# A change to a kernel

A Trainium2 kernel in raw Bass. Each change is traced through the code before it is run; then its result is given, and at the end why.

## The inputs

From the reference program:

~~~python
D_MODEL = 1024
BATCH = 1
SEQ = 256
DEPTH = 2
CTX_LEN = 256
GRID_W = 64
N_MIXERS = 2
EXPAND = 2
D_INNER = EXPAND * D_MODEL
MLSTM_HEADS = 4
MLSTM_HEAD_DIM = D_INNER // MLSTM_HEADS
CHUNK = 64
CONV_K = 3
FOURIER_GROUPS = 8
FOURIER_GROUP_DIM = D_INNER // FOURIER_GROUPS
N_MLSTM_LAYERS = (DEPTH + 1) // 2
N_FOURIER_LAYERS = DEPTH // 2
LAST_MLSTM = ((DEPTH - 1) // N_MIXERS) * N_MIXERS
EPS = 1e-6
H = MLSTM_HEADS
DH = MLSTM_HEAD_DIM
N_EVEN = (DEPTH + 1) // 2
N_ODD = DEPTH // 2
D_A = D_MODEL // 2
A_CONV = 3
D_B = D_MODEL // 2
POOL_WINDOWS = (2, 4, 8, 16)
POOL_GROUPS = len(POOL_WINDOWS)
POOL_GC = D_B // POOL_GROUPS
EV_IN = 3 * D_A + D_B
EV_MIX = D_A + D_B
D_C = D_MODEL // 2
HEAD_DIM = 64
H_C = D_C // HEAD_DIM
Q_BLOCK = 128
D_D = D_MODEL // 2
D_CONV = 31
OD_IN = 3 * D_C + H_C + 2 * D_D
OD_MIX = D_C + D_D
D_FF = int(math.ceil((8 * D_MODEL / 3) / 256) * 256)
ALPHA = (2.0 * DEPTH) ** 0.25
BETA = (8.0 * DEPTH) ** -0.25
LN_EPS = 1e-5
def setup_inputs(seed=0):
    out = dict(first_inputs(seed))
    for name, value in second_inputs(seed + 1).items():
        if name != "x":
            out[name + "_2"] = value
    return out
def setup_inputs(seed=0):
    import zlib
    import numpy as np
    out = dict(_drawn_inputs(seed))
    spreads = {}
    factors = {'m_conv_b': 2.893,
     'm_b_i': 21.848,
     'od_forget_b_2': 39.488,
     'od_dw_b_2': 8.0,
     'od_cn_g_2': 6.015,
     'od_cn_b_2': 21.749}
    for name, (base, spread) in spreads.items():
        noise = np.random.default_rng([zlib.crc32(name.encode()), seed]).standard_normal(out[name].shape)
        drawn = base * np.exp(spread * noise) if base else spread * noise
        out[name] = __import__('jax').numpy.asarray(drawn.astype(out[name].dtype))
    for name, factor in factors.items():
        out[name] = (out[name] * factor).astype(out[name].dtype)
    return out
~~~

## The kernel

This version passes the check below. Parts that the changes do not touch are left out, as marked.

~~~python
from contextlib import ExitStack
import numpy as np
import concourse.bass as bass
from concourse import mybir
F32 = mybir.dt.float32
F32R = mybir.dt.float32r
ALU = mybir.AluOpType
ACT = mybir.ActivationFunctionType
AX = mybir.AxisListType
P = 128
D = 1024
KD = D // P
SEQ = 256
CTX = 256
TOK = CTX + SEQ
E = 2048
KE = E // P
HEADS = 4
DH = E // HEADS
HC = DH // P
# ... lines 21 to 40 left out
UNROLL = 4
# ... lines 42 to 44 left out
N_ADA0, N_XM, N_QK, N_OZ, N_ADA1, N_MOUT = 8, 8, 8, 16, 16, 8
# ... lines 46 to 50 left out
for _name, _n in (("xm", N_XM), ("qk", N_QK), ("oz", N_OZ), ("mout", N_MOUT),
# ... lines 52 to 58 left out
ODIN_BLOCKS = (0, 1, 2, 3, 4, 6, 5, 7, 8, 9)
def block_of(q):
    if STARTS["oz"] <= q < STARTS["mout"]:
        t = q - STARTS["oz"]
        q = STARTS["oz"] + 2 * (t // 4) + t % 2 + N_OZ // 2 * (t % 4 // 2)
# ... lines 64 to 97 left out
def since(kind, name):
    total = 0
    for other, (n, centred, split, keep) in NORMS.items():
# ... lines 101 to 103 left out
        total += {"mean": centred, "centred": centred * n, "var": 1, "root": 1, "hi": split * n,
# ... lines 105 to 109 left out
    def step(self, ins):
        ins.then_inc(self.sem, 1)
        self.n += 1
# ... lines 113 to 120 left out
def program(nc, w_in, x_in, ctx_in, vec_in, vec2_in, cst_in, dft_in, fsel_in, row_in, out):
    with ExitStack() as ctx:
        sems = {}
        def S(name):
            if name not in sems:
                sems[name] = ctx.enter_context(nc.semaphore(name))
            return sems[name]
        def tensors(stack):
            return lambda name, shape, dtype=F32: stack.enter_context(nc.sbuf_tensor(name, list(shape), dtype))
# ... lines 130 to 141 left out
        ones_h = sb("ones_h", (P, P))
        ones = sb("ones", (P, P))
        modl = sb("modl", (P, 6 * KD, 2))
        scl = sb("scl", (P, 3 * KD))
        eps = sb("eps", (P, 2))
        rstd = sb("rstd", (P, TOK))
        warm = sb("warm", (P, 1))
        def one_place(name, shape, *others):
            out = []
            for n, (nm, sh, dt) in enumerate((*others, (name, shape, F32))):
                stack = first if n == len(others) else ExitStack()
                out.append(tensors(stack)(nm, sh, dt))
                if stack is not first:
                    stack.close()
            return out
        first = ExitStack()
        sa = tensors(first)
        both_stack = ExitStack()
        h = tensors(both_stack)("h", (P, 2, 2, KD, SEQ), F32R)
        both_stack.close()
        hc, hl = h[:, 0], h[:, 1]
        head_hi, room = one_place("room", (P, KE, CTX), ("head_hi", (P, KE * CTX), F32R))
        sa("hl_room", (P, KE, SEQ))
        xsplit, y_hi, o_sb = one_place("o_sb", (P, KE, SEQ), ("xsplit", (P, 2, HC, TOK), F32R),
                                       ("y_hi", (P, KE, SEQ), F32R))
        ada_room, head_lo, wexp2 = one_place("wexp", (P, 2, 2, 4, SEQ), ("ada_room", (P, KE, SEQ), F32),
                                             ("head_lo", (P, KE * SEQ), F32R))
        y_rest, V = one_place("V", (P, HC + KE, TOK), ("y_rest", (P, HC + KE, TOK), F32R))
# ... lines 170 to 176 stand in the diff
        def head_parts(a, tail):
            x2 = a[:, 0:HC * TOK].rearrange("p (k j) -> p k j", j=TOK)
            q = a[:, HC * TOK:HC * (TOK + QG)].rearrange("p (k j) -> p k j", j=QG)
            r = a[:, HC * (TOK + QG):HC * (TOK + QG) + (HC - 1) * SEQ].rearrange("p (k j) -> p k j", j=SEQ)
            return x2, q, [r[:, k, :] for k in range(HC - 1)] + [tail]
        (x2_hi, q_hi, r_hi), (x2_lo, q_lo, r_lo) = head_parts(head_hi, tail_hi), head_parts(head_lo, tail_lo[:, :])
        def conv_parts(hd):
            return (x2_hi, x2_lo) if hd % 2 else (xsplit[:, 0], xsplit[:, 1])
        gcol = sa("gcol", (P, 2, 4, HEADS))
        fold = sa("fold", (P, 32))
        gate_fold = sa("gate_fold", (P, 16))
        wexp = [wexp2[:, b] for b in range(2)]
        def ada_home(n):
            if n < 4:
                flat = (o_sb, ada_room)[n // 2][:, 8 * (n % 2):8 * (n % 2) + 8, :]
            elif n < 7:
                flat = V[:, 4 * (n - 2):4 * (n - 2) + 4, :]
            else:
                flat = xconv[:, KD:KD + 4, :]
            return flat.rearrange("p a b -> p (a b)")
        gates = V[:, KE + 2, :]
        em = [V[:, KE + 2 + n, :].rearrange("p (d j) -> p d j", d=2) for n in range(2)]
        z_sb = [V[:, KE + n, :].rearrange("p (b j) -> p b j", b=2) for n in range(2)]
        def y_lo(c):
            return y_rest[:, HC * (c // HC) + c % HC // 2, (c % 2) * SEQ:(c % 2 + 1) * SEQ]
        scores = xconv[:, :, 0:CTX].rearrange("p (h t) j -> p h t j", h=HEADS)
        def work(n):
            return room[:, 4 * n:4 * n + 4, :]
# ... lines 205 to 246 left out
        ps = ctx.enter_context(nc.psum_tensor("ps", [P, 8, 512], F32))
# ... lines 248 to 277 left out
        def _(sp):
# ... lines 279 to 282 left out
            def load_ada(a):
# ... lines 284 to 288 left out
                at = a if a < N_ADA0 else a + STARTS["mout"]
                sp.dma_start(ada_home(n), w_in[at]).then_inc(ada_loaded[n], 16)
# ... lines 291 to 329 left out
        def _(pe):
            mm = nc.tensor.matmul
# ... lines 332 to 336 left out
            def walk(n, q0, body):
                for t in range(min(n, UNROLL)):
                    slot(q0, body, t, t)
                at = UNROLL
                if n // UNROLL > 2:
# ... lines 342 to 344 left out
                    at = n // UNROLL * UNROLL
                for t in range(at, n):
                    slot(q0, body, t, t)
            def triple(dst, w, x, start, stop):
                (w_h, w_l), (x_h, x_l) = w, x
                mm(dst, w_h, x_h, start=start, stop=False, skip_group_check=True)
                mm(dst, w_h, x_l, start=False, stop=False, skip_group_check=True)
                return mm(dst, w_l, x_h, start=False, stop=stop, skip_group_check=True)
# ... lines 353 to 365 left out
            def column_sum(dst, weight, src, n, ready, done, before=0):
                for k in range(n):
                    if ready is not None:
                        pe.wait_ge(ready, before + k + 1)
                    last = mm(dst, weight, src(k), start=(k == 0), stop=(k == n - 1))
                last.then_inc(done, 1)
            pe.wait_ge(S("silc_ready"), 1)
            def ada_rows(a):
# ... lines 374 to 377 left out
                at, count = (a - N_ADA0, N_ADA1) if late else (a, N_ADA0)
                for j in range(2):
                    for g in range(4):
                        last = mm(ps[32 * g:32 * g + 32, 5 + late, 0:SEQ],
                                  silc[:, 4 * j + g, 30 - 2 * at:62 - 2 * at], w[:, 4 * j + g, :],
                                  start=(at == 0 and j == 0), stop=(at == count - 1 and j == 1),
                                  skip_group_check=True)
                last.then_inc(S("ada_done"), 1)
            def ada_turn(late):
# ... lines 387 to 390 left out
                for b in range(2):
                    col = (4 * N_ADA0 if late else 0) + n * b
                    last = mm(ps[:, 4, col:col + n], arow[:, b * P:(b + 1) * P], fold[:, 0:n],
                              start=True, stop=True)
                last.then_inc(S("ada_turned"), 1)
            for a in range(N_ADA0):
                ada_rows(a)
                if a == 2:
                    pe.wait_ge(S("ones_ready"), 3)
                    column_sum(ps[:, 7, :], ones_d[:, :], lambda k: V[:, k, :], KD, S("squares_0"),
# ... lines 401 to 459 left out
            def query_gates(hd):
# ... lines 461 to 463 left out
                for e in range(HC):
                    last = mm(ps[32 * e:32 * e + 32, 2, :], vcol("gate_w", (HC * hd + e) * 16, 32),
                              V[:, HC * hd + e, :], start=True, stop=True, skip_group_check=True)
                last.then_inc(S("query_gates_done"), 1)
            def queries_to_tokens(hd):
                pe.wait_ge(S("lo_ready"), 2 * (STARTS["qk"] + 2 * hd + 1) + 2)
                pe.wait_ge(S("query_gates_moved"), hd + 1)
                for d in range(HC):
                    mm(ps[:, 3 + d, SEQ:QG], rstd[:, d * P:(d + 1) * P], fold[:, 0:16],
                       start=True, stop=False, skip_group_check=True)
# ... lines 474 to 494 left out
            def gates_of(hd):
                for d in range(HC):
                    mm(ps[32 * d:32 * d + 32, 7, :], conv_gates[:, d, :, :], xconv[:, HC * hd + d, :],
                       start=(hd == 0), stop=False, skip_group_check=True)
                for e in range(HC):
                    g = (e + 1) % HC
                    n = 32 if g else 16
                    last = mm(ps[32 * g:32 * g + n, 7, :], vcol("gate_w", (2 * KE + HC * hd + e) * 16, n),
                              V[:, HC + HC * hd + e, :], start=False, stop=(hd == HEADS - 1), skip_group_check=True)
# ... lines 504 to 523 left out
            for g in range(4):
                last = mm(ps[0:4, g, :], gate_fold[:, 4 * g:4 * g + 4], gates, start=True, stop=True)
# ... lines 526 to 536 left out
            def mout_half(t, half):
                c = 2 * t + half
                if t == 0 and half == 0:
                    pe.wait_ge(S("oz_moved"), N_OZ)
# ... lines 541 to 543 left out
                for m in range(KD):
                    last = triple(acc[:, m, :], [w[:, t % 2, half, m * P:(m + 1) * P] for w in deep_tiles],
                                  (y_hi[:, c, :], y_lo(c)), c == 0 and m % 2 == 0, half == 1)
                    if t == N_MOUT - 1 and half == 1 and m in (1, 3, 5):
                        last.then_inc(S("bank_summed"), 1)
                last.then_inc(S("slot_done") if half else S("half_used"), 1)
            def halves(a, z):
                for n in range(a, z):
                    if n < 2 * N_OZ:
                        oz_half(n // 2, n % 2)
                    else:
                        mout_half((n - 2 * N_OZ) // 2, n % 2)
            def columns():
                pe.wait_ge(S("g_ready"), 1)
                pe.wait_ge(S("scores_moved"), HEADS)
                for d in range(2):
                    for t in range(4):
                        last = nc.tensor.transpose(ps[:, 4, (d * 4 + t) * 4:(d * 4 + t) * 4 + 4],
                                                   grow(d)[:, 0, t // 2, (t % 2) * P:(t % 2 + 1) * P],
                                                   ident[0:HEADS, 0:HEADS])
                last.then_inc(S("gcol_done"), 1)
            def spread(hd):
                if hd:
                    pe.wait_ge(S("diag_ready"), hd)
                    pe.wait_ge(S("wexp_ready"), hd)
                else:
                    pe.wait_ge(S("floor_ready"), 1)
                sel = cc("select", hd * P, (hd + 1) * P)
                mm(ps[:, 0, :], sel, room[:, 4:6, :], start=True, stop=True)
                mm(ps[:, 1, :], sel, room[:, 6:8, :], start=True, stop=True).then_inc(S("spread_done"), 1)
            def denominators(hd):
# ... lines 575 to 582 stand in the diff
                    pe.wait_ge(S("gcol_ready"), 1)
                if hd:
                    pe.wait_ge(S("heads_moved"), hd)
                for e in range(HC):
                    for t in range(4):
                        last = mm(ps[:, (4 if hd < HEADS - 1 else 0) + e // 2, (e % 2) * SEQ:(e % 2 + 1) * SEQ],
                                  V[:, HC * hd + t, e * P:(e + 1) * P], scores[:, hd, t, :],
                                  start=(t == 0), stop=(t == 3))
                last.then_inc(S("values_done"), 1)
            def head_mean(hd):
                pe.wait_ge(S("heads_moved"), hd + 1)
                if hd:
                    pe.wait_ge(S("head_root"), hd)
                column_sum(ps[:, 3, 0:SEQ], ones_h[:, :], lambda k: work(2 * (hd % 2))[:, k, :], HC, None,
# ... lines 597 to 604 stand in the diff
            spread(0)
            halves(8, 11)
# ... lines 607 to 621 stand in the diff
                               S("norm_mean"), since("in", name))
                column_sum(var_ps, weight[:, :], lambda k: sqs[:, k, :], n, S("norm_squares"),
                           S("norm_var"), since("squares", name))
            def grouped_sum(src, ready, before, part):
                for j in range(2):
                    for g in range(4):
                        pe.wait_ge(ready, before + 4 * j + g + 1)
                        last = mm(ps[32 * g:32 * g + 32, 2, part * SEQ:(part + 1) * SEQ], ones_d[:, 0:32],
                                  src[:, 4 * j + g, :], start=(j == 0), stop=(j == 1), skip_group_check=True)
                last.then_inc(S("norm_part"), 1)
            def fold_groups(name, part, dst, done):
                pe.wait_ge(S("ones_ready"), 4)
                pe.wait_ge(S("norm_part_moved"), since("part", name) + NORMS[name][1] * part + 1)
                mm(dst, ones[:, :], gate[:, part, :], start=True, stop=True).then_inc(done, 1)
            def centring(name):
                grouped_sum(X, S("norm_in"), since("in", name), 0)
                fold_groups(name, 0, raw_mean, S("norm_mean"))
            def raw_project(n, name, norm, moved, before=0, last_slot=None, cols=SEQ + 2):
                def body(t, u, s, half):
                    fixed = isinstance(t, int)
                    bank = PAIRS[3 if fixed and t == N_FFI - 1 else u]
                    if half == 0:
                        if not fixed or t >= 4:
                            pe.wait_ge(moved, t + (before - 3 + 2 * (fixed and t == N_FFI - 1)))
                        if fixed and t == 1:
                            grouped_sum(sq, S("norm_squares"), since("squares", norm), 1)
                        if fixed and t == 3:
                            pe.wait_ge(S("norm_root"), since("root", norm) + 1)
# ... lines 650 to 692 left out
            def pool_map():
                pe.wait_ge(S("evin_moved"), N_EVIN - 2)
                for g in range(KH):
                    pe.wait_ge(S("pooled_ready"), g + 1)
                    last = mm(ps[:, 4 + g // 2, (g % 2) * SEQ:(g % 2 + 1) * SEQ], pool_w[:, g, :], h2[:, g, :],
# ... lines 698 to 708 left out
            def forget():
                pe.wait_ge(S("norm_out"), since("out", "ffn0") + KD)
                for k in range(KD):
                    last = mm(ps[0:FH, 4, 0:SEQ], forget_w[:, k, :], X[:, k, :], start=(k == 0),
# ... lines 713 to 732 left out
            def logits(hd):
# ... lines 734 to 736 left out
                for t in range(2):
                    n, at = P * (t + 1), t * SEQ
                    mm(ps[:, bank, at:at + n], U[:, hd, t * P:(t + 1) * P], U[:, FH + hd, 0:n],
                       start=True, stop=False, skip_group_check=True)
                    last = mm(ps[:, bank, at + n - P:at + n], ident, cc("mask_b"), start=False, stop=True,
                              skip_group_check=True)
# ... lines 743 to 752 left out
            def attend(hd):
# ... lines 754 to 759 left out
                at = SEQ * b
                mm(ps[:, c % 2, at:at + SEQ], vtok[:, 0, c * P:(c + 1) * P], probT[:, b, 0, :],
                   start=True, stop=False, skip_group_check=True)
                mm(ps[:, c % 2, at + P:at + SEQ], vtok[:, 1, c * P:(c + 1) * P], probT[:, b, 1, P:SEQ],
                   start=False, stop=True, skip_group_check=True).then_inc(S("attn_done"), 1)
# ... lines 765 to 782 left out
            def mixed_slot(t):
                def body(t, u, s, half):
                    c = (KH + 2 * t + half) % (2 * KH)
                    if t == 0 and half == 1:
# ... lines 787 to 790 left out
                        column_sum(conv_mean, ones_h[:, :], lambda k: acc31[:, k, :], KH, S("norm_in"),
# ... lines 792 to 808 left out
            column_sum(conv_var, ones_h[:, :], lambda k: sq[:, k, :], KH, S("norm_squares"),
# ... lines 810 to 815 left out
        def _(act):
            do = nc.scalar.activation
            chain = Chain(act, S("act_order"))
            def hi(q, i=0, per=0, halves=(0, 1)):
# ... lines 820 to 822 left out
                for half in halves:
# ... lines 824 to 826 left out
                    do(w_hi[:, q % 2, part], ring[:, q % RING, part], ACT.Copy).then_inc(S("hi_ready"), 1)
            def load_root():
                chain.join()
                chain.step(do(warm[:, :], eps[:, 0:1], ACT.Sqrt))
            def units(n, name, body=None):
# ... lines 832 to 841 left out
                at = UNROLL
                if n // UNROLL > 2:
# ... lines 844 to 846 left out
                    at = (n // UNROLL - 1) * UNROLL
                for t in range(at, n):
# ... lines 849 to 855 left out
            do(silc[:, :, 30:32], vcol("c", 0, 2 * KD).rearrange("p (k t) -> p k t", t=2), ACT.Silu)\
                .then_inc(S("silc_ready"), 1)
            def move_rows(late):
# ... lines 859 to 861 left out
                do(arow[:, :], ps[:, 5 + late, 0:SEQ], ACT.Copy).then_inc(S("ada_moved"), 1)
# ... lines 863 to 869 left out
            do(rstd[:, :], ps[:, 7, :], ACT.Sqrt, bias=eps[:, 0:1]).then_inc(S("root_0"), 1)
# ... lines 871 to 873 left out
            for k in range(KD):
                if k == 4:
                    hi(STARTS["xm"] + 1)
                for t, col, dst in ((0, 1, hc), (1, 0, hl)):
                    act.wait_ge(S("rooted_0"), 2 * t + k // 4 + 1)
                    do(dst[:, 0, k, :], V[:, k, t * CTX:t * CTX + SEQ], ACT.Identity,
                       bias=modl[:, k, col:col + 1], scale=scl[:, t * KD + k:t * KD + k + 1])\
# ... lines 881 to 883 left out
            def move_xm(i, u):
                act.wait_ge(S("slot_done"), i * 2 + (STARTS["xm"] + u + 1))
                for b in range(2):
                    do(V[:, i * 4 + (HC + 2 * u + b), :], ps[:, 2 * u + b, :], ACT.Copy)\
# ... lines 888 to 898 left out
            def round_head(hd):
# ... lines 900 to 903 left out
                for k in range(HC):
                    act.wait_ge(S("xconv_ready"), HC * hd + k + 1)
                    do(conv_parts(hd)[0][:, k, :], xconv[:, HC * hd + k, :], ACT.Copy).then_inc(S("xc_rounded"), 1)
# ... lines 907 to 919 left out
            for hd in range(HEADS):
# ... lines 921 to 925 left out
                for e in range(HC):
                    act.wait_ge(S("queries_turned"), 4 * hd + e + 1)
                    do(V[:, HC * hd + e, :], ps[:, TQ_BANKS[e], :], ACT.Copy).then_inc(S("queries_turned_moved"), 1)
                for e in range(HC):
                    act.wait_ge(S("keys_turned"), 4 * hd + e + 1)
                    ins = do(head_tiles[0][:, 1, e, :], ps[:, TK_BANKS[e], :], ACT.Copy)
                    if e % 2:
                        ins.then_inc(S("hi_ready"), 1)
                do(q_hi[:, :, SEQ:], key_gate_weights(hd), ACT.Copy, scale=DH ** -0.5)\
                    .then_inc(S("key_gates_rounded"), 1)
                act.wait_ge(S("query_gates_done"), hd + 1)
                do(rstd[:, :], ps[:, 2, :], ACT.Copy).then_inc(S("query_gates_moved"), 1)
                for b in range(2):
# ... lines 939 to 942 left out
                    do(q_hi[:, 2 * b:2 * b + 2, 0:SEQ], ps[:, b, :].rearrange("p (e j) -> p e j", e=2), ACT.Copy,
                       scale=DH ** -0.5).then_inc(S("qk_rounded"), 1)
# ... lines 945 to 949 left out
                for d in range(HC):
# ... lines 951 to 954 left out
                    do(r_hi[d], ps[:, 3 + d, 0:SEQ], ACT.Copy).then_inc(S("qk_rounded"), 1)
                if hd == HEADS - 1:
                    hi(STARTS["qk"] + 2 * hd + 3)
                for t in range(4):
                    act.wait_ge(S("v_turned"), 4 * hd + t + 1)
                    do(V[:, HC * hd + t, :], ps[:, t, :], ACT.Copy).then_inc(S("v_moved"), 1)
            def softplus_of_minus(x, t, ready, done):
# ... lines 962 to 964 left out
                chain.step(do(t, t, ACT.Exp, scale=-1.0))
                chain.join()
                do(t, t, ACT.Ln, bias=1.0).then_inc(done, 1)
# ... lines 968 to 977 left out
            def next_slot(t):
                hi(STARTS["oz"] + t + 2)
                if t < N_OZ:
                    move_oz(t)
            def weigh(hd):
                w = wexp[hd % 2]
                act.wait_ge(S("spread_done"), hd + 1)
                if hd >= 2:
                    act.wait_ge(S("probs_ready"), hd - 1)
                else:
                    act.wait_ge(S("gcol_ready"), 1)
                    act.wait_ge(S("wexp_clear"), 4)
                chain.step(do(em[hd % 2], ps[:, 1, :].rearrange("p (d j) -> p d j", d=2), ACT.Copy))
                act.wait_ge(S("diag_ready"), hd + 1)
                for d, t, lo, hi in ((0, 0, 0, SEQ), (0, 1, 0, SEQ), (0, 2, P, SEQ),
                                     (1, 0, 0, SEQ), (1, 1, 0, SEQ), (1, 3, 0, P)):
                    chain.step(do(w[:, d, t, lo:hi], ps[:, 0, d * SEQ + lo:d * SEQ + hi], ACT.Exp,
                                  bias=gcol[:, d, t, hd:hd + 1]))
                for n, (d, t, lo) in enumerate(((0, 2, 0), (0, 3, P), (1, 2, 0), (1, 3, P))):
                    last = do(w[:, d, t, lo:lo + P], w[:, d, t, lo:lo + P], ACT.Exp)
                    if n < 3:
                        chain.step(last)
                last.then_inc(S("wexp_ready"), 1)
            def move_values(hd):
                act.wait_ge(S("values_done"), hd + 1)
                if hd >= 2:
                    act.wait_ge(S("y_ready"), hd - 1)
                at = 4 if hd < HEADS - 1 else 0
                do(work(2 * (hd % 2)), ps[:, at:at + 2, :].rearrange("p b (c j) -> p (b c) j", c=2), ACT.Copy)\
                    .then_inc(S("heads_moved"), 1)
            def squares(hd):
                act.wait_ge(S("head_centred"), hd + 1)
# ... lines 1010 to 1020 stand in the diff
                do(y_hi[:, HC * hd:HC * hd + HC, :], work(2 * (hd % 2)), ACT.Copy).then_inc(S("y_rounded"), 1)
            for t in range(3):
                next_slot(t)
            act.wait_ge(S("m_ready"), 1)
            do(grow(3)[:, 0], grow(3)[:, 0], ACT.Exp, scale=-1.0).then_inc(S("floor_ready"), 1)
            next_slot(3)
# ... lines 1027 to 1033 stand in the diff
                move_values(n)
                if n:
# ... lines 1036 to 1043 stand in the diff
                   ACT.Copy).then_inc(S("shift_hi"), 1)
            for t in range(N_OZ + 2, N_OZ + N_MOUT - 1):
                next_slot(t)
            act.wait_ge(S("y_ready"), HEADS)
            round_shift(modl[:, 3 * KD:4 * KD, 0])
            load_root()
            hi(STARTS["fin"] + 1, halves=(0,))
            def norm(name, bias, n=KD, src=X, centred=True, split=True, keep=True):
                for k in range(n):
                    kind = "centred" if centred else "in"
                    act.wait_ge(S(f"norm_{kind}"), since(kind, name) + k + 1)
                    do(sq[:, k, :], src[:, k, :], ACT.Square).then_inc(S("norm_squares"), 1)
                act.wait_ge(S("norm_var"), since("var", name) + 1)
                e = 1 if centred else 0
                do(rstd[:, 0:SEQ], var_ps, ACT.Sqrt, bias=eps[:, e:e + 1]).then_inc(S("norm_root"), 1)
                def shift(dst, k, done):
                    act.wait_ge(S("norm_scaled"), since("scaled", name) + k + 1)
                    if bias is None:
                        do(dst[:, k, :], sq[:, k, :], ACT.Copy).then_inc(done, 1)
                    else:
                        do(dst[:, k, :], sq[:, k, :], ACT.Identity, bias=bias(k)).then_inc(done, 1)
                if split:
                    for k in range(n):
                        shift(x_hi, k, S("norm_hi"))
                if keep:
                    for k in range(n):
                        shift(X, k, S("norm_out"))
            def split_raw(name, stage, gain):
                centred = NORMS[name][1]
                if centred:
                    hi(STARTS[stage] + 1, halves=(1,))
                    act.wait_ge(S("norm_part"), since("part", name) + 1)
                    do(gate[:, 0, :], ps[:, 2, 0:SEQ], ACT.Copy).then_inc(S("norm_part_moved"), 1)
                kind = "centred" if centred else "in"
                for k in range(KD):
                    act.wait_ge(S(f"norm_{kind}"), since(kind, name) + k + 1)
                    do(x_hi[:, k, :], X[:, k, :], ACT.Copy, scale=gain(k)).then_inc(S("norm_hi"), 1)
                    do(sq[:, k, :], X[:, k, :], ACT.Square).then_inc(S("norm_squares"), 1)
                if not centred:
                    hi(STARTS[stage] + 1, halves=(1,))
                act.wait_ge(S("norm_part"), since("part", name) + centred + 1)
                do(gate[:, 1, :], ps[:, 2, SEQ:2 * SEQ], ACT.Copy).then_inc(S("norm_part_moved"), 1)
            def raw_root(name):
                act.wait_ge(S("norm_var"), since("var", name) + 1)
                e = 1 if NORMS[name][1] else 0
                do(rstd[:, 0:SEQ], raw_var, ACT.Sqrt, bias=eps[:, e:e + 1]).then_inc(S("norm_root"), 1)
            split_raw("rms1", "fin", lambda k: scl[:, 2 * KD + k:2 * KD + k + 1])
            def move_fin(t, u):
# ... lines 1092 to 1098 left out
                for b in range(2):
                    if t < 8:
                        last = do(g_hi[:, 2 * t + b, :], product[t % 2][:, b, :], ACT.Identity,
                                  bias=shift_of[:, u, b:b + 1])
                    else:
                        last = do(zf[:, 2 * (t - 8) + b, :], product[t % 2][:, b, :], ACT.Silu,
                                  bias=shift_of[:, u, b:b + 1])
# ... lines 1106 to 1108 left out
            for t in range(N_FIN):
                hi(STARTS["fin"] + t + 2)
                move_fin(t, t % 4)
                if t == 9:
                    act.wait_ge(S("dft_ready"), 16)
                    do(dft_parts[0], dft[:, :, :], ACT.Copy).then_inc(S("dft_rounded"), 1)
            for g in range(GROUPS):
                if g >= 2:
                    act.wait_ge(S("f_done"), g - 1)
                for n in range(2):
                    act.wait_ge(S("pq_done"), 2 * g + n + 1)
                    do(pq[0][:, g % 2, n, :], ps[:, 2 * (g % 2) + n, 0:DFT_C], ACT.Copy).then_inc(S("pq_rounded"), 1)
# ... lines 1121 to 1128 left out
            def feed_forward(l):
                name = f"mix{l}"
                split_raw(name, f"ffi{l}", lambda k: vcol(f"mix_g{l}", k))
                def gating(t, u):
# ... lines 1133 to 1138 left out
                    do(gate[:, u % 2, :], product[u % 2][:, 0, :], ACT.Silu, bias=shift_of[:, u, 0:1])\
                        .then_inc(S("gate_ready"), 1)
                    if fixed and 16 <= t < 20:
                        for k in range(2 * t - 32, 2 * t - 30):
                            act.wait_ge(S("norm_scaled"), since("scaled", name) + k + 1)
                            do(X[:, k, :], X[:, k, :], ACT.Identity, bias=vcol(f"mix_b{l}", k))\
# ... lines 1145 to 1150 left out
            def move_odin(t):
# ... lines 1152 to 1161 left out
                if t < 8:
                    at = 4 * ODIN_BLOCKS[t] - 16
                    chain.step(do(U[0:FD, at:at + 4:2, :], src[0:FD], ACT.Copy))
                    last = do(U[FD:P, at + 1:at + 4:2, :], src[FD:P], ACT.Copy)
                else:
                    last = do(vtok[:, :, (t - 8) * SEQ:(t - 7) * SEQ], src, ACT.Copy)
                last.then_inc(S("odin_moved"), 1)
            def exponentials(hd):
                act.wait_ge(S("max_ready"), hd + 1)
                for t in range(2):
                    n = P * (t + 1)
                    last = do(logit[:, hd, t, 0:n], ps[:, 4 + hd % 4, t * SEQ:t * SEQ + n], ACT.Exp, scale=FD ** -0.5,
                              bias=stat[:, 1, 2 * hd + t:2 * hd + t + 1],
# ... lines 1175 to 1178 left out
            def weighed(hd):
                act.wait_ge(S("sum_ready"), hd + 1)
                for t in range(2):
                    a = logit[:, hd, t, 0:P * (t + 1)]
                    last = do(a, a, ACT.Copy, scale=stat[:, 2, 2 * hd + t:2 * hd + t + 1])
# ... lines 1184 to 1186 left out
            def move_turned(hd):
# ... lines 1188 to 1190 left out
                chain.step(do(probT[:, hd % 2, 0, :], ps[:, 2 + hd % 2, 0:SEQ], ACT.Copy))
                do(probT[:, hd % 2, 1, P:SEQ], ps[:, 2 + hd % 2, 3 * P:4 * P], ACT.Copy)\
                    .then_inc(S("probT_moved"), 1)
            def round_attention(c):
                act.wait_ge(S("attn_done"), 2 * c + 2)
                chain.step(do(g_hi[0:FD, KH + c, :], ps[0:FD, c % 2, 0:SEQ], ACT.Copy))
                do(g_hi[FD:P, KH + c, :], ps[FD:P, c % 2, SEQ:2 * SEQ], ACT.Copy).then_inc(S("attn_rounded"), 1)
# ... lines 1198 to 1246 left out
            do(rstd[:, 0:SEQ], conv_var, ACT.Sqrt, bias=eps[:, 1:2]).then_inc(S("norm_root"), 1)
            for k in range(KH):
                act.wait_ge(S("norm_scaled"), since("scaled", "conv") + k + 1)
                do(sq[:, k, :], acc31[:, k, :], ACT.Silu, bias=vcol("cn_b", k)).then_inc(S("conv_whole"), 1)
# ... lines 1251 to 1253 left out
            hi(STARTS["odout"] + 5, halves=(0,))
            feed_forward(1)
        @block.gpsimd
        def _(pool):
# ... lines 1258 to 1322 left out
        def _(dve):
            v = nc.vector
            chain = Chain(dve, S("dve_order"))
            def lo(q, i=0, per=0, halves=(0, 1)):
                if isinstance(q, int) and q >= SLOTS:
                    return
                for half in halves:
# ... lines 1330 to 1333 left out
            def units(n, name, body=None):
                q0 = STARTS[name]
                for t in range(min(n, UNROLL)):
                    lo(q0 + t + 2, halves=() if body is None and t == n - 1 else (0, 1))
                    if body is not None:
                        body(t, t)
                at = UNROLL
                if n // UNROLL > 2:
# ... lines 1342 to 1346 left out
                    at = (n // UNROLL - 1) * UNROLL
                for t in range(at, n):
                    lo(q0 + t + 2, halves=() if body is None and t == n - 1 else (0, 1))
                    if body is not None:
                        body(t, t % 4)
            v.memset(silc[:, :, :], 0.0).then_inc(S("silc_clear"), 1)
            chain.step(v.memset(eps[:, 0:1], RMS_EPS))
            chain.step(v.memset(eps[:, 1:2], LN_EPS))
            v.memset(ones_d[:, :], 1.0 / D).then_inc(S("ones_ready"), 1)
            v.memset(ones_h[:, :], 1.0 / HALF).then_inc(S("ones_ready"), 1)
            v.memset(ones[:, :], 1.0).then_inc(S("ones_ready"), 1)
# ... lines 1358 to 1366 left out
            chain.step(v.reciprocal(rstd[:, :], rstd[:, :]))
# ... lines 1368 to 1370 left out
            for t, src in enumerate((ctx_room, X)):
                for h in range(2):
                    k = slice(KD // 2 * h, KD // 2 * (h + 1))
                    v.tensor_tensor(V[:, k, t * CTX:t * CTX + SEQ], src[:, k, :],
                                    wide(rstd[:, t * CTX:t * CTX + SEQ], KD // 2), ALU.mult)\
# ... lines 1376 to 1517 left out
            v.tensor_tensor(rows2(0), rows2(0), rows2(6), ALU.subtract).then_inc(S("g_ready"), 1)
            dve.wait_ge(S("g_ready"), 1)
            scan(4, 0, 0.0, ALU.max, ALU.max)
            lo(STARTS["oz"] + 3)
            lat = lambda a: grow(a, 2)[:, :, 1, :]
            chain.step(v.tensor_tensor(grow(3)[:, 0], lat(4), lat(6), ALU.add))
            chain.step(v.tensor_scalar(grow(2)[:, 0], lat(4), -1.0, None, ALU.mult))
            chain.join()
            v.tensor_scalar(grow(3)[:, 0], grow(3)[:, 0], -88.0, None, ALU.max).then_inc(S("m_ready"), 1)
            lo(STARTS["oz"] + 4)
            dve.wait_ge(S("gcol_done"), 1)
            v.tensor_copy(gcol[:, :, :, :].rearrange("p d t h -> p (d t h)"), ps[:, 4, 0:32])\
                .then_inc(S("gcol_ready"), 1)
            dve.wait_ge(S("gcol_ready"), 1)
            def mask_diagonals(hd):
                dve.wait_ge(S("spread_done"), hd + 1)
                if hd >= 2:
                    dve.wait_ge(S("den_done"), hd - 1)
                for n, (d, t, lo) in enumerate(((0, 2, 0), (0, 3, P), (1, 2, 0), (1, 3, P))):
                    ins = v.scalar_tensor_tensor(wexp[hd % 2][:, d, t, lo:lo + P], ps[:, 0, d * SEQ + lo:d * SEQ + lo + P],
                                                 gcol[:, d, t, hd:hd + 1], cc("mask_b" if d else "mask_f"),
                                                 ALU.add, ALU.add)
                    if n < 3:
                        chain.step(ins)
                ins.then_inc(S("diag_ready"), 1)
            def normalise(hd):
                w = wexp[hd % 2]
                dve.wait_ge(S("den_done"), hd + 1)
# ... lines 1546 to 1554 stand in the diff
                for d in range(2):
                    chain.step(v.tensor_tensor(w[:, d], w[:, d], wide(r[:, d, :], 4), ALU.mult))
                chain.join()
                v.tensor_tensor(scores[:, hd], w[:, 0], w[:, 1], ALU.add).then_inc(S("probs_ready"), 1)
            def centre(hd):
                dve.wait_ge(S("head_mean"), hd + 1)
                a = work(2 * (hd % 2))
                v.tensor_tensor(a, a, wide(ps[:, 3, 0:SEQ], HC), ALU.subtract).then_inc(S("head_centred"), 1)
            def weigh_scores(hd):
                dve.wait_ge(S("wexp_ready"), hd + 1)
                w = wexp[hd % 2]
                chain.step(v.tensor_tensor(w[:, 0], w[:, 0], scores[:, hd], ALU.mult))
                v.tensor_tensor(w[:, 1], w[:, 1], scores[:, hd], ALU.mult).then_inc(S("weighted_ready"), 1)
                dve.wait_ge(S("weighted_ready"), hd + 1)
            def apply_z(n):
                dve.wait_ge(S("oz_moved"), 4 * (n // 2) + n % 2 + 3)
                for a, name in ((o_sb, "ln_w"), (xconv, "skip")):
                    for b in range(2):
                        c = 2 * n + b
                        t = a[:, c, :] if name == "ln_w" else a[:, c, CTX:TOK]
                        v.scalar_tensor_tensor(t, t, vcol(name, c), z_sb[n % 2][:, b, :], ALU.mult, ALU.mult)\
                            .then_inc(S("z_applied"), 1)
            def finish_head(hd):
                a = work(2 * (hd % 2))
                c = slice(HC * hd, HC * hd + HC)
                dve.wait_ge(S("z_applied"), 8 * (hd + 1))
                dve.wait_ge(S("head_root"), hd + 1)
                chain.step(v.reciprocal(rstd[:, 0:SEQ], rstd[:, 0:SEQ]))
                chain.join()
                chain.step(v.tensor_tensor(a, a, wide(rstd[:, 0:SEQ], HC), ALU.mult))
                chain.join()
                chain.step(v.tensor_tensor(a, a, o_sb[:, c, :], ALU.mult))
                chain.join()
                v.tensor_tensor(a, a, xconv[:, c, CTX:TOK], ALU.add).then_inc(S("head_scaled"), 1)
            def rest_of_y(hd):
                dve.wait_ge(S("y_rounded"), hd + 1)
                c = slice(HC * hd, HC * hd + HC)
                dst = y_rest[:, HC * hd:HC * hd + 2, :].rearrange("p r (b j) -> p (r b) j", b=2)
                v.tensor_tensor(dst, work(2 * (hd % 2)), y_hi[:, c, :], ALU.subtract).then_inc(S("y_ready"), 1)
            mask_diagonals(0)
            lo(STARTS["oz"] + 5)
            apply_z(0)
            apply_z(1)
            weigh_scores(0)
            lo(STARTS["oz"] + 6)
            for n in range(HEADS):
                normalise(n)
                lo(STARTS["oz"] + 7 + 3 * n)
                if n + 1 < HEADS:
                    mask_diagonals(n + 1)
                lo(STARTS["oz"] + 8 + 3 * n)
                if n:
                    finish_head(n - 1)
                if n + 1 < HEADS:
                    weigh_scores(n + 1)
                centre(n)
                if n:
                    rest_of_y(n - 1)
                for z in ((2,), (3,), (4, 5), (6, 7))[n]:
# ... lines 1614 to 1622 stand in the diff
            def norm(name, gain, centred, n=KD, src=X, bias=None, split=True, late=None):
                dst = sq if src is X else src
                if centred:
                    dve.wait_ge(S("norm_mean"), since("mean", name) + 1)
                    for k in range(n):
                        v.tensor_tensor(src[:, k, :], src[:, k, :], mean_ps, ALU.subtract)\
                            .then_inc(S("norm_centred"), 1)
                if late is not None:
                    lo(late, halves=(1,))
                if centred:
                    dve.wait_ge(S("norm_centred"), since("centred", name) + n)
                dve.wait_ge(S("norm_root"), since("root", name) + 1)
                chain.step(v.reciprocal(rstd[:, 0:SEQ], rstd[:, 0:SEQ]))
                chain.join()
                for k in range(n + split):
                    if k < n:
                        v.scalar_tensor_tensor(dst[:, k, :], src[:, k, :], gain(k), rstd[:, 0:SEQ],
                                               ALU.mult, ALU.mult).then_inc(S("norm_scaled"), 1)
                    if split and k >= 1:
                        k -= 1
                        dve.wait_ge(S("norm_hi"), since("hi", name) + k + 1)
                        v.scalar_tensor_tensor(x_lo[:, k, :], sq[:, k, :], 0.0 if bias is None else bias(k),
                                               x_hi[:, k, :], ALU.add, ALU.subtract)\
                            .then_inc(S("norm_split"), 1)
            def residual(name, stage, index, term):
                for m in range(KD):
                    if m % 2 == 0:
# ... lines 1650 to 1654 left out
                lo(STARTS[after[stage]] + 1, halves=(0,))
                dve.wait_ge(S("norm_in"), since("in", name) + KD)
            def rest_of_shift(n, bias):
                dve.wait_ge(S("shift_hi"), n + 1)
                v.tensor_tensor(x_both[1][:, :, SEQ:], bias.rearrange("p (k o) -> p k o", o=1)
                                .to_broadcast([P, KD, 2]), x_both[0][:, :, SEQ:], ALU.subtract)
            def raw_norm(name, stage, index, term, gain):
# ... lines 1662 to 1675 left out
                if centred:
                    lo(STARTS[after[stage]] + 1, halves=(0,))
# ... lines 1678 to 1685 left out
                lo(STARTS[after[stage]] + 1, halves=(1,) if centred else (0, 1))
            def raw_inverse(name):
                dve.wait_ge(S("norm_root"), since("root", name) + 1)
                chain.step(v.reciprocal(rstd[:, 0:SEQ], rstd[:, 0:SEQ]))
                chain.join()
            def raw_product(dst, bank):
                return v.tensor_tensor(dst, ps[:, bank:bank + 2, 0:SEQ], wide(rstd[:, 0:SEQ], 2), ALU.mult)
# ... lines 1693 to 1793 left out
            for t in range(N_EVIN):
# ... lines 1795 to 1800 left out
                if t == 1:
                    for k in range(KD):
                        v.scalar_tensor_tensor(X[:, k, :], X[:, k, :], vcol("norm_f", k), rstd[:, 0:SEQ],
# ... lines 1804 to 1832 left out
            def feed_forward(l):
                name = f"mix{l}"
                def gating(t, u):
# ... lines 1836 to 1849 left out
                    if fixed and 1 <= t < 4:
                        for k in range(KD)[3 * t - 3:3 * t]:
                            v.scalar_tensor_tensor(X[:, k, :], X[:, k, :], vcol(f"mix_g{l}", k), rstd[:, 0:SEQ],
# ... lines 1853 to 1856 left out
                norm(f"ffn{l}", lambda k: vcol(f"ffn_g{l}", k), True, bias=lambda k: vcol(f"ffn_b{l}", k),
# ... lines 1858 to 1983 left out
            dve.wait_ge(S("norm_root"), since("root", "conv") + 1)
            chain.step(v.reciprocal(rstd[:, 0:SEQ], rstd[:, 0:SEQ]))
            chain.join()
            dve.wait_ge(S("norm_centred"), since("centred", "conv") + KH)
            for k in range(KH):
                v.scalar_tensor_tensor(acc31[:, k, :], acc31[:, k, :], vcol("cn_g", k), rstd[:, 0:SEQ],
# ... lines 1990 to 2092 left out
~~~

## The check

Each version is built for the chip and then run in the instruction-level simulator with its race detector on. The run must end, and the outputs must be finite and agree with the reference within bounds. A version can fail by a data race, a semaphore race, a deadlock, NaN or inf, wrong values, a read of memory that it has not written, or a refusal by the build. The simulator fills memory that was never written with NaN and refuses most reads of bytes that still belong to an earlier tile. The race detector takes semaphore waits and drains, with what follows from them, as order. Queue order serves between TensorE's matmuls and transposes, except in the row-tile case below; on another engine it does not order a compute instruction's write after an earlier compute instruction's read, whatever the distance. It also counts as data races, when nothing orders them, two engines on one PSUM bank and 32-partition quadrant, reads included; two matmuls from different row tiles of one tiling mode into one bank and quadrant; and two Pool instructions in which different Q7 cores both read or both write the same 16 partitions, the cores being counted from each operand's start partition. A wait on an engine's compute instruction covers its earlier compute instructions. Most reads of SBUF or PSUM bytes last written under another tensor's name are refused, padding included.

## Change 1, to the kernel above

~~~diff
--- before.py
+++ after.py
@@ -170,7 +170,7 @@
         xconv = sa("xconv", (P, KE, TOK))
         arow, tail_lo, ones_row = one_place("ones_row", (HEADS, CTX), ("arow", (P, SEQ), F32),
                                             ("tail_lo", (P, SEQ), F32R))
-        silc, gate_and_tail, _ = one_place("gate_room", (P, 2, SEQ), ("silc", (P, KD, 62), F32),
+        silc, gate_and_tail, den_parts = one_place("den_parts", (P, 2, SEQ), ("silc", (P, KD, 62), F32),
                                            ("gate_and_tail", (P, 2, SEQ), F32R))
         tail_hi = gate_and_tail[:, 1, :]
         conv_gates = sa("conv_gates", (P, HC, 2, 16))
@@ -575,8 +575,12 @@
                 pe.wait_ge(S("weighted_ready"), hd + 1)
                 w = wexp[hd % 2]
                 for t in range(4):
-                    last = mm(ps[:, 2, :], ones[:, :], w[:, :, t, :], start=(t == 0), stop=(t == 3))
-                last.then_inc(S("den_done"), 1)
+                    last = mm(ps[32 * t:32 * t + 32, 2, :], ones[:, 0:32], w[:, :, t, :], start=True, stop=True,
+                              skip_group_check=True)
+                last.then_inc(S("den_parts_done"), 1)
+            def fold_denominators(hd):
+                pe.wait_ge(S("den_parts_moved"), hd + 1)
+                mm(ps[:, 2, :], ones[:, :], den_parts[:, :, :], start=True, stop=True).then_inc(S("den_done"), 1)
             def mix_values(hd):
                 pe.wait_ge(S("probs_ready"), hd + 1)
                 if hd == 0:
@@ -597,8 +601,13 @@
                            S("head_mean"))
             def head_var(hd):
                 pe.wait_ge(S("head_squares"), hd + 1)
-                column_sum(ps[:, 3, SEQ:2 * SEQ], ones_h[:, :], lambda k: work(3)[:, k, :], HC, None,
-                           S("head_var"))
+                for c in range(HC):
+                    last = mm(ps[32 * c:32 * c + 32, 3, SEQ:2 * SEQ], ones_h[:, 0:32], work(3)[:, c, :],
+                              start=True, stop=True, skip_group_check=True)
+                last.then_inc(S("var_parts_done"), 1)
+            def fold_var(hd):
+                pe.wait_ge(S("var_parts_moved"), hd + 1)
+                mm(ps[:, 3, SEQ:2 * SEQ], ones[:, :], arow[:, :], start=True, stop=True).then_inc(S("head_var"), 1)
             halves(0, 7)
             columns()
             halves(7, 8)
@@ -607,15 +616,22 @@
             for n in range(HEADS):
                 at = 11 + 6 * n
                 denominators(n)
-                halves(at, at + 3)
+                halves(at, at + 1)
+                fold_denominators(n)
+                if n:
+                    fold_var(n - 1)
+                halves(at + 1, at + 4)
                 if n + 1 < HEADS:
                     spread(n + 1)
                 mix_values(n)
-                halves(at + 3, at + 4)
+                halves(at + 4, at + 5)
                 head_mean(n)
-                halves(at + 4, at + 6)
+                halves(at + 5, at + 6)
                 head_var(n)
-            halves(11 + 6 * HEADS, 2 * (N_OZ + N_MOUT))
+            at = 11 + 6 * HEADS
+            halves(at, at + 1)
+            fold_var(HEADS - 1)
+            halves(at + 1, 2 * (N_OZ + N_MOUT))
             def norm(name, centred, n=KD, weight=ones_d, src=X, sqs=sq):
                 if centred:
                     column_sum(mean_ps, weight[:, :], lambda k: src[:, k, :], n, S("norm_in"),
@@ -1010,11 +1026,17 @@
                 if hd:
                     act.wait_ge(S("head_var"), hd)
                 do(work(3), work(2 * (hd % 2)), ACT.Square).then_inc(S("head_squares"), 1)
+            def move_den(hd):
+                act.wait_ge(S("den_parts_done"), hd + 1)
+                do(den_parts[:, :, :], ps[:, 2, :], ACT.Copy).then_inc(S("den_parts_moved"), 1)
+            def move_var(hd):
+                act.wait_ge(S("var_parts_done"), hd + 1)
+                do(arow[:, :], ps[:, 3, SEQ:2 * SEQ], ACT.Copy).then_inc(S("var_parts_moved"), 1)
             def root(hd):
                 act.wait_ge(S("head_var"), hd + 1)
                 if hd:
                     act.wait_ge(S("y_rounded"), hd)
-                do(rstd[:, 0:SEQ], ps[:, 3, SEQ:2 * SEQ], ACT.Sqrt, bias=eps[:, 0:1])\
+                do(rstd[:, 0:SEQ], ps[:, 3, SEQ:2 * SEQ], ACT.Sqrt, bias=eps[:, 0:1], scale=1.0 / 32)\
                     .then_inc(S("head_root"), 1)
             def round_y(hd):
                 act.wait_ge(S("head_scaled"), hd + 1)
@@ -1027,7 +1049,10 @@
             weigh(0)
             next_slot(4)
             for n in range(HEADS):
+                move_den(n)
                 next_slot(5 + 3 * n)
+                if n:
+                    root(n - 1)
                 next_slot(6 + 3 * n)
                 if n + 1 < HEADS:
                     weigh(n + 1)
@@ -1036,8 +1061,9 @@
                     round_y(n - 1)
                 squares(n)
                 next_slot(7 + 3 * n)
-                root(n)
+                move_var(n)
             next_slot(N_OZ + 1)
+            root(HEADS - 1)
             round_y(HEADS - 1)
             def round_shift(bias):
                 do(x_both[0][:, :, SEQ:], bias.rearrange("p (k o) -> p k o", o=1).to_broadcast([P, KD, 2]),
@@ -1546,9 +1572,9 @@
                 r = em[hd % 2]
                 chain.join()
                 den = ps[:, 2, :].rearrange("p (d j) -> p d j", d=2)
-                chain.step(v.scalar_tensor_tensor(r, den, -1.0, r, ALU.mult, ALU.max))
+                chain.step(v.scalar_tensor_tensor(r, den, -1.0 / 32, r, ALU.mult, ALU.max))
                 chain.join()
-                chain.step(v.tensor_tensor(r, den, r, ALU.max))
+                chain.step(v.scalar_tensor_tensor(r, den, 1.0 / 32, r, ALU.mult, ALU.max))
                 chain.join()
                 chain.step(v.reciprocal(r, r))
                 chain.join()
@@ -1614,9 +1640,8 @@
                     apply_z(z)
                 lo(STARTS["oz"] + 9 + 3 * n)
             lo(STARTS["mout"] + 3)
-            dve.wait_ge(S("den_done"), HEADS)
+            finish_head(HEADS - 1)
             v.memset(ones[:, :], 1.0 / 32).then_inc(S("ones_ready"), 1)
-            finish_head(HEADS - 1)
             rest_of_y(HEADS - 1)
             for t in range(4, N_MOUT + 1):
                 lo(STARTS["mout"] + t)
~~~

### Trace

1. The hunks, in the diff's order.
 - The placeholder `gate_room` becomes a used tensor `den_parts` (P,2,256) F32, over the bytes of `silc` and `gate_and_tail`.
 - `denominators`: four matmuls of 32 columns into bank 2, one per quadrant, with `den_parts_done`. A new `fold_denominators` waits `den_parts_moved` and increments `den_done`.
 - `head_var`: four quadrant matmuls into bank 3, columns 256:512, with `var_parts_done`. A new `fold_var` reads `arow` and increments `head_var`.
 - PE loop: folds added, halves shifted by one, `fold_var(3)` after half 35.
 - ACT: `move_den`, `move_var`, and `root` with scale 1/32. `root(n-1)` moves into iteration n and `root(3)` after `next_slot(17)`.
 - DVE: the denominator is scaled by 1/32. The memset of `ones` moves behind `finish_head(3)` and the wait on `den_done` goes.

2. Arithmetic. Part t writes `ones[:, 0:32]` transposed times `w[:, :, t, :]`, so each of the 32 rows of quadrant t holds the column sum of tile t. `ones` is 1.0 until the late memset. The fold sums 128 rows, giving 32 times the total. DVE forms max(-den/32, r), then max(den/32, that), which is the old max of |den| and the floor. For the variance, `ones_h` is 1/HALF = 1/512 = 1/DH, the fold gives 32 times the variance, and `root` applies `scale=1.0 / 32` before adding eps, since ScalarE computes func(scale*in + bias). The values agree.

3. Is each new operand legal? The outputs are 32 partitions by 512 or 256 fp32, each within one bank, starting at 0/32/64/96. K is 128 throughout, so all four share the one row span and differ only in column tile; no two row tiles meet in a bank. Each part has `start=True`, which clears only its own quadrant, and each fold starts its own group. The new `scalar_tensor_tensor` has one PSUM input and one SBUF input, the same shape as its neighbour.
 `do(den_parts[:, :, :], ps[:, 2, :], ACT.Copy)` pairs [128,2,256] with [128,512]. Both name 512 contiguous elements per partition and the bytes match in order. Other printed copies rearrange to equal shapes, for example the one to `em`. Whether the builder demands equal shapes is not in the printed lines, so this remains a risk without a finding.

4. Ownership of the `den_parts` bytes. The earlier uses are `silc` (ada) and `tail_hi` (the last of `r_hi`, in head preparation). PE consumes those before `denominators(0)`, and `move_den(0)` waits `den_parts_done` ≥ 1, a later PE instruction covering the earlier reads. `move_den` writes 512 words per partition under `den_parts`, and the fold reads them under that name after `den_parts_moved` ≥ n+1. Can `move_den(1)` overwrite what fold 0 reads? It waits `den_parts_done` ≥ 2, issued by PE after fold 0, so no.

5. Ownership of `arow`. The bytes are shared with `tail_lo` and `ones_row`. `tail_lo` ends with head preparation. The printed scan precedes `m_ready`, which ACT waits on before its loop. `move_var(n)` writes all 128x256 as `arow`, and `fold_var(n)` waits `var_parts_moved` ≥ n+1. The next write waits `var_parts_done` ≥ n+2, behind the fold. Placements of later tensors over these bytes are in left-out lines.

6. Bank 2. `move_den(n)` reads after the parts, and the fold writes after `den_parts_moved`. `normalise(n)` reads after `den_done` ≥ n+1. Parts for n+1 wait `weighted_ready` ≥ n+2, incremented by DVE in `weigh_scores(n+1)` after `normalise(n)`. Closed.

7. Bank 3. `head_mean(n)` writes columns 0:256 after `head_root` ≥ n, so `root(n-1)` has read. `centre(n)` reads, then squares follow `head_centred`. `head_var(n)` waits `head_squares` ≥ n+1, so DVE is out of the bank. `move_var(n)` reads before `fold_var(n)`, and `root(n)` waits `head_var` ≥ n+1. No two engines meet.

8. `work(3)` and `rstd`. `squares(n)` waits `head_var` ≥ n; that count now comes from `fold_var(n-1)`, later than the matmuls reading `work(3)`. `root(n-1)` waits `y_rounded` ≥ n-1, given by `round_y(n-2)` in iteration n-1, itself after `head_scaled`. For `root(3)` the count is 3, from `round_y(2)`. The old `rstd` was fully read.

9. Deadlock, first trip (n=0). PE: parts 0 after `weighted_ready` 1, half 11, fold waits ACT's `move_den(0)`, which needs only the parts. ACT `next_slot(5)` needs half 11. DVE gets `den_done`, normalises, then splits slot 7. Halves 12 and 13 use slot 6, whose `lo` precedes the loop. Half 14 now comes before `spread(1)`: its slot 7 needs `hi` from `next_slot(5)` and `lo(7)`, which DVE issues before `mask_diagonals(1)`. No cycle.

10. Middle trip (n=2). PE: half 23, fold 2, `fold_var(1)` waits `var_parts_moved` 2, made at the end of ACT iteration 1. ACT: `move_den(2)`, `next_slot(11)`, `root(1)`, `next_slot(12)`, `weigh(3)`. DVE `finish_head(1)` needs `head_root` 2 (now present) and `z_applied` 16, from pairs 0 to 3. Halves 24 to 26 need slots 12 and 13, `hi(13)` coming in `next_slot(11)` and `lo(13)` after `normalise(2)`. PE `head_mean(2)` waits `head_root` 2, already given. It moves.

11. Last trip (n=3). PE: half 29, fold 3, `fold_var(2)`, halves 30 to 32, then `mix_values(3)`. Half 32 is `mout_half(0, 0)` and used to follow `mix_values(3)`, whose `heads_moved` ≥ 3 protected banks 4 and 5 holding head 2's values. Is that protection lost? `mout_half` waits `oz_moved` ≥ 16, ACT's sixteenth move in `next_slot(15)`. ACT ran `move_values(2)` in iteration 2, before that, and a wait on an engine's compute instruction covers its earlier compute instructions. Closed. No cycle either: `next_slot(15)` needs half 31, `root(2)` needs `fold_var(2)`, both ahead of half 32. `mix_values(3)` itself uses banks 0 and 1.

12. Tail. ACT: `next_slot(16)` needs half 33, `move_var(3)` needs `head_var(3)`'s parts, `next_slot(17)` needs half 35, then `root(3)`. PE: half 33, mean, half 34, parts, half 35, `fold_var(3)`. Half 35's slot 17 has `hi` from `next_slot(15)` and `lo(17)` before `finish_head(2)`. DVE `lo(19)` needs half 35 and `hi(19)`, both before `root(3)`. Then `finish_head(3)`, `y_rounded` 4, `y_ready` 4. Mout halves from c = 12 come later. Slot 20 follows `round_y(3)` on ACT and `rest_of_y(3)` on DVE, neither needing half 40.

13. The removed wait. The memset of `ones` must follow PE's last read, `fold_var(3)`. DVE first waits `head_root` ≥ 4; `root(3)` waited `head_var` ≥ 4, incremented by that fold. `ones_ready` still reaches 4. `mask_diagonals` with `den_done` ≥ hd-1 now sees a later event than the reads of `w`.

14. Weighing. No race, stale byte or cycle follows from the printed lines. The riskiest new access is half 32's write of the banks head 2 used, closed by `pe.wait_ge(S("oz_moved"), N_OZ)`. The remaining doubts are the unequal shapes in `move_den` and the unseen placement of later tensors. The forecast is a pass.

Verdict before the run: it passes the check (chance of passing: 77 in 100).

### Result

The version passed the check. It also gave the right result on a Trainium2 chip.

## Why change 1 passed

A near version failed with a data race:

~~~text
RaceCondition: Single-core race (core 0)
WRITE(ones) without proper synchronization with prior op READ(ones) which is PE instruction #2424, but this WRITE is only synchronized with PE instructions through #2423.
Prior Instruction I-2979 :  PE Matmult wait:S[var_parts_moved]>=4 out=[dt.float32@ps_set+1792:[[4096, 128], [1, 256]]] in=[dt.float32@arow_set:[[256, 128], [1, 256]], dt.float32@ones_set:[[128, 128], [1, 128]]] start_tensor_calc=True stop_tensor_calc=True tile_size=(128, 128) tile_position=(0, 0)  update:S[head_var]++1
Current Instruction I-11922 : DVE Memset wait:S[den_done]>=4 out=[dt.float32@ones_set:[[128, 128], [1, 128]]] mode=Const constant=1023410176  update:S[ones_ready]++1
~~~

From that version to this one:

~~~diff
--- before.py
+++ after.py
@@ -621,11 +621,11 @@
                 if n:
                     fold_var(n - 1)
-                halves(at + 1, at + 3)
+                halves(at + 1, at + 4)
                 if n + 1 < HEADS:
                     spread(n + 1)
                 mix_values(n)
-                halves(at + 3, at + 4)
+                halves(at + 4, at + 5)
                 head_mean(n)
-                halves(at + 4, at + 6)
+                halves(at + 5, at + 6)
                 head_var(n)
             at = 11 + 6 * HEADS
@@ -1641,7 +1641,6 @@
                 lo(STARTS["oz"] + 9 + 3 * n)
             lo(STARTS["mout"] + 3)
-            dve.wait_ge(S("den_done"), HEADS)
+            finish_head(HEADS - 1)
             v.memset(ones[:, :], 1.0 / 32).then_inc(S("ones_ready"), 1)
-            finish_head(HEADS - 1)
             rest_of_y(HEADS - 1)
             for t in range(4, N_MOUT + 1):
~~~

The place most easily broken is the last rewrite of `ones`. `fold_var` makes `ones` a PE operand once more: `mm(ps[:, 3, SEQ:2 * SEQ], ones[:, :], arow[:, :], ...)`, and for head 3 it runs after `halves(at, at + 1)`, later than `fold_denominators(3)`.

Here `finish_head(HEADS - 1)` stands before `v.memset(ones[:, :], 1.0 / 32)`. Inside it `dve.wait_ge(S("head_root"), hd + 1)` asks for 4. `root(3)` reaches that only after `act.wait_ge(S("head_var"), hd + 1)`, and the fold gives `head_var` its fourth increment. The chain fold, root, memset orders the write.

The near version kept `dve.wait_ge(S("den_done"), HEADS)` there and put `finish_head` after the memset. `den_done` 4 comes from the earlier fold. The message names the pair: PE I-2979, reading `ones_set` and updating `head_var`, and DVE memset I-11922, waiting `den_done` >= 4. It was ordered only through PE #2423, while the read is #2424. The rule, a read needs a wait that covers it before another engine's write, comes from the check and the message.

The moved halves do not touch this pair. What they would have done alone is not run.

The trace in hindsight. Step 13 decided it: it follows `head_root` 4 to `head_var` 4 to `fold_var(3)`, the order whose lack the near version's message shows. The result settles the doubt of step 3: the build took the [128,2,256] output with the [128,512] input in `move_den`. It also settles, for this version, the unseen later placements over `den_parts` and `arow`. Step 5 on `ones_row` and `tail_lo`, step 11 on the banks of `acc`, and step 12 on which half `lo` and `hi` wait for rested on left-out lines. Step 14 named half 32 as the riskiest access; the near version's run points instead to the `ones` memset, which step 13 had closed.

To carry over. When a change adds a later reader of a constant tensor that another engine rewrites, check that the wait before the rewrite is reached through the increment of the new last reader or of a later compute instruction on its engine, or through an increment behind an explicit drain of that engine after the new last reader, not through an earlier reader's semaphore.
